# A change to a kernel

A Trainium2 kernel in raw Bass. Each change is traced through the code before it is run; then its result is given, and at the end why.

## The inputs

From the reference program:

~~~python
D_MODEL = 1024
BATCH = 1
SEQ = 256
DEPTH = 2
GRID_W = 64
CTX_LEN = 256
EPS = 1e-6
ROPE_THETA = 10000.0
NEG = -1e30
HEAD_DIM = 64
BLOCK = 128
WINDOW = 128
FOURIER_DIM = D_MODEL // 2
FOURIER_GROUPS = 4
FOURIER_GROUP_DIM = FOURIER_DIM // FOURIER_GROUPS
WIN_HEADS = (D_MODEL // 2) // HEAD_DIM
WIN_KV_HEADS = WIN_HEADS // 4
MIX_IN_DIM = FOURIER_DIM + (WIN_HEADS + 2 * WIN_KV_HEADS) * HEAD_DIM
DIFF_HEADS = D_MODEL // (2 * HEAD_DIM)
FFN_DIM = 2816
N_EXPERTS = 8
TOP_K = 2
EXPERT_DIM = 7 * D_MODEL // 2
kernel_name = "hybrid_fourier_window_diffattn_moe_dit"
_drawn_inputs = setup_inputs
def setup_inputs(seed: int = 0) -> dict:
    key = jax.random.key(seed)
    ks = jax.random.split(key, 20)
    n_even = (DEPTH + 1) // 2
    n_odd = DEPTH // 2
    f32 = jnp.float32
    def w(k, shape, fan_in, gain=1.0):
        return jax.random.normal(k, shape, f32) * (gain * fan_in ** -0.5)
    return {
        "x": jax.random.normal(ks[0], (BATCH, SEQ, D_MODEL), f32),
        "c": jax.random.normal(ks[1], (BATCH, D_MODEL), f32),
        "ctx": jax.random.normal(ks[2], (BATCH, CTX_LEN, D_MODEL), f32),
        "c_ctx": jax.random.normal(ks[3], (D_MODEL,), f32),
        "ada_w": w(ks[4], (DEPTH, D_MODEL, 6 * D_MODEL), D_MODEL, 0.5),
        "ada_b": 0.01 * jax.random.normal(ks[5], (DEPTH, 6 * D_MODEL), f32),
        "norm_g": 1.0 + 0.01 * jax.random.normal(ks[6], (DEPTH, 4, D_MODEL), f32),
        "mix_in_w": w(ks[7], (n_even, D_MODEL, MIX_IN_DIM), D_MODEL),
        "mix_out_w": w(ks[8], (n_even, D_MODEL, D_MODEL), D_MODEL),
        "win_sink": 0.5 * jax.random.normal(ks[9], (n_even, WIN_HEADS), f32),
        "diff_qkv_w": w(ks[10], (n_odd, D_MODEL, 3 * D_MODEL), D_MODEL),
        "diff_out_w": w(ks[11], (n_odd, D_MODEL, D_MODEL), D_MODEL),
        "diff_lambda": 0.1 * jax.random.normal(ks[12], (n_odd, 4, HEAD_DIM), f32),
        "diff_subln_g": 1.0 + 0.01 * jax.random.normal(ks[13], (n_odd, 2 * HEAD_DIM), f32),
        "ffn_in_w": w(ks[14], (n_even, D_MODEL, 2 * FFN_DIM), D_MODEL),
        "ffn_out_w": w(ks[15], (n_even, FFN_DIM, D_MODEL), FFN_DIM),
        "router_w": w(ks[16], (n_odd, D_MODEL, N_EXPERTS), D_MODEL),
        "expert_in_w": w(ks[17], (n_odd, N_EXPERTS, D_MODEL, 2 * EXPERT_DIM), D_MODEL),
        "expert_out_w": w(ks[18], (n_odd, N_EXPERTS, EXPERT_DIM, D_MODEL), EXPERT_DIM),
    }
def setup_inputs(seed=0):
    import zlib
    import numpy as np
    out = dict(_drawn_inputs(seed))
    spreads = {}
    factors = {'norm_g': 3.357, 'win_sink': 64.0, 'diff_subln_g': 26.904}
    for name, (base, spread) in spreads.items():
        noise = np.random.default_rng([zlib.crc32(name.encode()), seed]).standard_normal(out[name].shape)
        drawn = base * np.exp(spread * noise) if base else spread * noise
        out[name] = __import__('jax').numpy.asarray(drawn.astype(out[name].dtype))
    for name, factor in factors.items():
        out[name] = (out[name] * factor).astype(out[name].dtype)
    return out
~~~

## The kernel

This version passes the check below. Parts that the changes do not touch are left out, as marked.

~~~python
from contextlib import ExitStack
import math
import numpy as np
import concourse.bass as bass
from concourse import mybir
F32 = mybir.dt.float32
F32R = mybir.dt.float32r
I32 = mybir.dt.int32
ACT = mybir.ActivationFunctionType
ALU = mybir.AluOpType
AX_X = mybir.AxisListType.X
P = 128
D = 1024
DK = D // P
SEQ = 256
TILES = 4
XT = 2
# ... lines 18 to 22 left out
NE = 8
ED = 3584
CAP = 96
GROUP = 32
SMALL = 64
SMALL_PLACES = (1, 4, 7)
N_SMALL = len(SMALL_PLACES)
STEPS = 4
WIDTH = [1024, 1024, 1024, 512]
ROUNDS = 3
RING0 = 17
RING = 14
SCALE = HD ** -0.5
LAM_INIT = 0.8 - 0.6 * math.exp(-0.3)
RAW = 6
SPL = 3
BLK = 2048
# ... lines 40 to 44 left out
B_DOUT = B_QKV + 12
B_MOE = B_DOUT + 4
GROUPS = 6
ADA_BLOCKS = GROUPS * DK
N_RAW = B_MOE + ADA_BLOCKS
def step_blocks(kind, s_, ahead=0):
    return [(kind, s_, b, ahead) for b in range(WIDTH[s_] // (128 if kind == "in" else 256))]
HEAD = step_blocks("in", 0)
LAST = []
for s_ in range(1, STEPS):
    LAST += step_blocks("in", s_) + step_blocks("out", s_ - 1)
CYCLE = LAST + step_blocks("in", 0, 1) + step_blocks("out", STEPS - 1)
LAST = LAST + step_blocks("out", STEPS - 1)
EB = len(CYCLE)
ROUND = HEAD + CYCLE * (NE - 1) + LAST
# ... lines 60 to 77 left out
    at = 2 * (i - 6) + place - 1
    return [PE_ADA + 16 + 2 * at + n for n in range(2)] if 0 <= at < 4 else []
SUM_AT = {(4, 6): 3, (6, 6): 4, (8, 7): 5}
U0 = 16
T0 = 32
C0 = 16
U1 = 16
T_ID, T_TRI, T_ROPE, T_DFT = 0, 128, 384, 576
# ... lines 86 to 116 left out
def backbone(nc, x, c, ctx_in, c_ctx, ada_w, ada_b, norm_g, mix_in_w, mix_out_w, win_sink, diff_qkv_w,
# ... lines 118 to 120 left out
    def sb(name, shape, dt=F32):
        return stack.enter_context(nc.sbuf_tensor(name, shape, dt))
    RES = sb("residual", [P, TILES, D])
    WRAW = sb("w_raw", [P, RAW, BLK])
    ID = sb("ident", [P, P])
    CST = sb("cond_stationary", [P, DK, 32])
    MROW = sb("mod_rows", [40, 2, P])
    COL = sb("mod_cols", [P, 40])
    ACOL = sb("scale_cols", [P, 2, DK])
# ... lines 130 to 135 left out
    RSTD = sb("rstd", [P, 16])
# ... lines 137 to 141 left out
    SUMS = sb("row_sums", [P, 4])
    RL = sb("row_recip", [P, 8])
    NRL = sb("row_recip_lam", [P, 4])
    LAM = sb("lam", [P, 4])
    GSUB = sb("subln_col", [P, 2])
    CNT = sb("overflow", [1, 1], I32)
    RANK = sb("ranks", [P, 4, NE])
    PAIR = sb("rank_pairs", [P, NE, NE])
    ORD = sb("order", [1, NE], I32)
# ... lines 151 to 156 stand in the diff
    CUR = sb("cur_pa", [P, 2, XT])
    def area(*specs):
        with ExitStack() as s:
            return [s.enter_context(nc.sbuf_tensor(n, sh, dt)) for n, sh, dt in specs]
    W0 = 2 * SPL * BLK + 8192
    WHI, WLO, HT, WORK, MODB, T2 = area(("w_hi", [P, SPL, BLK], F32R), ("w_lo", [P, SPL, BLK], F32R),
                                        ("h_t", [P, 2, DK, 512], F32R), ("work", [P, 12288], F32),
                                        ("mod_buf", [P, 1536], F32), ("tables", [P, 512], F32))
    _, ASP = area(("pad_a", [P, W0 + 12288], F32), ("act_split", [P, 2, 2, 512], F32R))
    _, ZT, P1, PT1 = area(("pad_z", [P, W0 - 8192], F32), ("z_t1", [P, 2, DK, 256], F32R), ("p1", [P, 4, 512], F32),
                          ("pt1", [P, 4, 256], F32))
    _, POST2 = area(("pad_p", [P, W0 - 4096], F32), ("post2", [P, 4, D], F32))
    (WMOE, HTE, YS, PTR, YACC, ONEHOT, SIL) = area(
        ("w_moe", [P, 2 * SPL, BLK], F32), ("h_te", [P, DK, CAP], F32), ("y_split", [P, 2, D], F32R),
        ("onehot_t", [P, 2 * P], F32R), ("y_acc", [P, XT, D], F32), ("onehot", [P, XT, CAP], F32),
# ... lines 172 to 178 stand in the diff
        return ASP[:, part, k, :] if k < 2 else HT[:, part, (k - 2) % 8, :]
    def work(off, *dims):
        n = int(np.prod(dims))
        v = WORK[:, off:off + n]
        if len(dims) == 1:
            return v
        names = "abcd"[:len(dims)]
        return v.rearrange(f"p ({' '.join(names)}) -> p {' '.join(names)}",
                           **{k: d for k, d in zip(names[1:], dims[1:])})
# ... lines 188 to 206 left out
    OA = work(10240, XT, D)
    ROT1 = MODB[:, 0:512]
    XN = {0: work(5120, TILES, D), 1: work(0, TILES, D), 2: work(4096, TILES, D)}
    TF = {0: work(0, 2, 512), 1: work(4096, 2, 512), 2: work(8192, 2, 512)}
    JUNK0 = work(1024, D)
    POST = {0: (work(5120, 2, D), work(7168, D), (work(8192, D), work(10240, D)), work(9216, D)),
# ... lines 213 to 219 stand in the diff
    MT = MODB[:, 0:1024].rearrange("p (g n) -> p g n", g=2)
    PT2 = PT1.rearrange("p a b -> p (a b)").rearrange("p (u c q) -> p u c q", u=2, c=4)
# ... lines 222 to 224 left out
    UPPER, ONES, IOTA, IOTA8 = TM[:, 0:P], TM[:, P:2 * P], TM[:, 2 * P:3 * P], TM[:, 3 * P:3 * P + 16]
    mod = nc.dram_tensor("mod_scratch", [2, 2, 6 * D], F32, kind="Internal").ap()
# ... lines 227 to 233 stand in the diff
    w_landed = [sem(f"w_landed{i}") for i in range(RING0)]
    hi_done = sem("hi_done")
    lo_done = sem("lo_done")
    used = sem("used")
# ... lines 238 to 241 left out
    tab_in = sem("tab_in")
    rope_in = sem("rope_in")
# ... lines 244 to 251 stand in the diff
    cond_tr = sem("cond_tr")
    cond_rdy = sem("cond_rdy")
# ... lines 254 to 259 left out
    cols_tr = sem("cols_tr")
    cols_read = sem("cols_read")
    sq_done = sem("sq_done")
# ... lines 263 to 276 left out
    prod_done = sem("prod_done")
    post_done = sem("post_done")
    dve_chain = sem("dve_chain")
# ... lines 280 to 298 left out
    pv_done = sem("pv_done")
# ... lines 300 to 312 left out
    o_norm = sem("o_norm")
    o_tr = sem("o_tr")
# ... lines 315 to 320 stand in the diff
    e_ready = sem("e_ready")
    pos_rdy = sem("pos_rdy")
# ... lines 323 to 328 left out
    hte_ready = sem("hte_ready")
# ... lines 330 to 351 left out
    for n in range(2):
        blocks += cols512(mix_out_w[0], 0, 512 * n),
        src = mix_out_w[0, 512:1024, 512 * n:512 * n + 512].rearrange("(g j d) n -> g d j n", g=2, j=4)
# ... lines 355 to 371 left out
    raw_order = [("ada", a) for a in range(8)] + [("w", r) for r in range(5)]
# ... lines 373 to 378 left out
    for n, (kind, i) in enumerate(raw_order):
        s = n % RAW
        total[s] += 16 * (len(blocks[i]) if kind == "w" else 1)
        if kind == "w":
            slot_w[i], land_w[i] = s, total[s]
        else:
# ... lines 385 to 400 stand in the diff
        def count(top, size):
# ... lines 402 to 408 stand in the diff
        kind, s_ = ROUND[n][:2]
        w = ring(slot_of(rnd, n))
# ... lines 411 to 417 left out
    UNIT_BANK = {0: ((0, 1, 2, 3), (4, 5, 6, 7)), 1: ((0, 1, 2, 3), (4, 5, 6, 7)), 2: ((0, 1, 2, 3), (2, 3, 6, 7))}
    block = stack.enter_context(nc.Block())
    @block.sync
    def _(sp):
        sp.dma_start(MROW[0:8, 0, :], c[0].rearrange("(k p) -> k p", p=P)).then_inc(crow_in, 16)
        sp.dma_start(MROW[8:16, 0, :], c_ctx.rearrange("(k p) -> k p", p=P)).then_inc(crow_in, 16)
        sp.dma_start(ID[:], tables[:, T_ID:T_ID + P]).then_inc(crow_in, 16)
        for t in range(XT):
            sp.dma_start(RES[:, t, :], x[0, t * P:(t + 1) * P, :]).then_inc(x_in, 16)
        for n, (kind, i) in enumerate(raw_order):
            if n >= RAW:
                was, j = raw_order[n - RAW]
# ... lines 430 to 450 left out
        def fetch(rnd, e, n, order=None):
# ... lines 452 to 455 left out
            if kind == "out" and s_ < STEPS - 1:
                rows = expert_out_w[0, e, 1024 * s_ + 256 * b:1024 * s_ + 256 * b + 256, :]
                sp.dma_start(w, rows.rearrange("(p j) n -> p j n", j=2)).then_inc(done, 16)
            elif kind == "out":
                rows = expert_out_w[0, e, 1024 * s_ + 256 * b:1024 * s_ + 256 * b + 256, :]
                sp.dma_start(w, rows.rearrange("(j p) n -> p j n", p=P)).then_inc(done, 16)
            elif s_ < STEPS - 1:
                rows = expert_in_w[0, e, b * P:(b + 1) * P, :].rearrange("p (u n) -> p u n", u=2)
                sp.dma_start(w, rows[:, :, 1024 * s_:1024 * s_ + 1024]).then_inc(done, 16)
            else:
                for u in range(2):
                    rows = expert_in_w[0, e, 2 * b * P:(2 * b + 2) * P, ED * u + 1024 * s_:ED * u + ED]
                    sp.dma_start(w[:, :, u, :], rows.rearrange("(k p) n -> p k n", p=P)).then_inc(done, 16)
        def refill(rnd, e, n, turns=0):
            sp.wait_ge(used, moe_base(rnd) + turns * EB + max(n - RING + 1, 0))
            fetch(rnd, e, n)
        def experts(rnd):
# ... lines 473 to 485 stand in the diff
                for n in range(RING):
                    refill(rnd, 0, n)
            if rnd == 0:
                order = [0]
                for n in range(RING0, len(ROUND)):
                    if len(order) == 1 and ROUND[n][3]:
                        sp.wait_ge(order_rdy, 1)
                        order += [sp.value_load(ORD[0:1, j:j + 1], min_val=0, max_val=NE - 1) for j in RANK_AT[1:]]
                    sp.wait_ge(used, B_MOE + n - RING0 + 1)
# ... lines 495 to 506 left out
        with sp.If(more > 0):
            for rnd in range(1, ROUNDS):
                experts(rnd)
            sp.wait_ge(over_rdy, XT)
        sp.end_ifs()
        for t in range(XT):
            sp.wait_ge(fin_rdy, t + 1)
            sp.dma_start(out[0, t * P:(t + 1) * P, :], POST[3][2][t]).then_inc(out_done, 16)
        sp.wait_ge(out_done, 16 * XT)
    @block.gpsimd
    def _(pool):
        def bias(g):
            for c_ in range(4):
                at = 2048 * (g % 3) + 512 * c_
                src = ada_b[g // 3:g // 3 + 1, at:at + 512].broadcast_to([2, 512])
                pool.dma_start(MT[32 * c_:32 * c_ + 2, g % 2, :], src).then_inc(bias_in[g % 2], 16)
        def store(g):
            pool.wait_ge(ada_out, g + 1)
            for c_ in range(4):
                at = 2048 * (g % 3) + 512 * c_
# ... lines 527 to 549 stand in the diff
        bias(1)
        pool.wait_ge(row_tr, 1)
        bias(2)
        store(1)
        pool.wait_ge(mod_stored[1], 64)
        bias(3)
# ... lines 556 to 558 left out
        pool.wait_ge(pv_done, U0)
# ... lines 560 to 562 left out
        bias(5)
        store(4)
        store(5)
        pool.wait_ge(used, B_FFNOUT + 5)
        gate_rows(1)
        pool.wait_ge(used, B_QKV)
# ... lines 569 to 583 stand in the diff
        at = [0]
        def hi_upto(n):
            for b in range(at[0], min(n, B_MOE)):
                act.wait_ge(landed[slot_w[b]], land_w[b])
                if b >= SPL:
                    act.wait_ge(used, b - SPL + 1)
                act.activation(WHI[:, b % SPL, :], WRAW[:, slot_w[b], :], ACT.Copy).then_inc(hi_done, 1)
            at[0] = max(at[0], n)
        squared = [0]
        def sqrt(c0, n, count=D, of=None):
            act.wait_ge(*(of or (sq_done, squared[0])))
            act.activation(STD[:, c0:c0 + n], SS[:, c0:c0 + n], ACT.Sqrt, bias=EPSC[:],
                           scale=1.0 / count).then_inc(std_ready, 1)
        def square(src, junk, col):
            if squared[0]:
                act.wait_ge(sq_done, squared[0])
            squared[0] += 1
            act.activation(junk, src, ACT.Square, accum_out=SS[:, col:col + 1]).then_inc(sq_done, 1)
        def norm_hi(s, st, ahead=None):
# ... lines 603 to 664 left out
        at[0] = 1
# ... lines 666 to 804 left out
        for u in range(U1):
            p = u % 2
            act.wait_ge(p_tr, T0 + u + 1)
            if u >= 2:
                act.wait_ge(pv_done, U0 + u - 1)
            act.activation(PT2[:, p, :, :], ps[:, 4 + p, :].rearrange("p (c q) -> p c q", c=4),
                           ACT.Copy).then_inc(pt_even if p == 0 else pt_odd, 1)
# ... lines 812 to 819 left out
        output1(U1 - 1)
        sqrt(8, 8, 2 * HD, (o_raw, U1))
        act.wait_ge(lam_dve, 2)
        for b in range(4):
            act.wait_ge(o_tr, b + 1)
            act.activation(ZT[:, 0, 2 * b:2 * b + 2, :], ps[:, b, :].rearrange("p (h t) -> p h t", h=2), ACT.Copy,
# ... lines 826 to 856 stand in the diff
                J = STEPS * NE * rnd + e * STEPS
                h, q = WIDTH[s_] // 2, WIDTH[s_] // 4
                if s_:
                    act.wait_ge(used, base + e * EB + step_end(s_))
                else:
                    act.wait_ge(used, base + e * EB + 8 - ahead)
# ... lines 863 to 868 left out
            def transposed(e, s_):
                J = STEPS * NE * rnd + e * STEPS
                act.wait_ge(tr_ready, J + (s_ + 1))
                if capacity(rnd, e) == SMALL:
                    n = 4 * P if s_ < STEPS - 1 else 2 * P
                    act.activation(ACTT[:, s_ % 2, 0:n], ps[:, 5, 0:n], ACT.Copy).then_inc(actt_ready, 1)
# ... lines 875 to 886 left out
            def cycle(e, last=False):
# ... lines 888 to 891 left out
                cap = capacity(rnd, e)
                act.activation(PTR[0:cap, :], ps[0:cap, 7, 0:2 * P], ACT.Copy).then_inc(pt_done, 1)
# ... lines 894 to 896 left out
                if not last:
                    hte(NE * rnd + e + 2, capacity(rnd, 0 if rnd else e + 1))
                transposed(e, 3)
# ... lines 900 to 906 stand in the diff
                    cycle(e)
            else:
# ... lines 909 to 916 left out
        act.wait_ge(hn_done, XT)
        act.activation(STD[:, 0:1], EPSC[:], ACT.Sqrt, bias=EPSC[:], scale=1.0 / D)
        def finish(rounds, sq, std):
            for t in range(XT):
# ... lines 921 to 923 left out
                act.activation(POST[3][3], YACC[:, t, :], ACT.Square, accum_out=SS[:, 4 + t:5 + t]).then_inc(sq, 1)
# ... lines 925 to 934 left out
    def _(pe):
        def mm(out_, l, r, first, last):
            return pe.matmul(out_, l, r, start=first, stop=last, skip_group_check=True)
# ... lines 938 to 969 left out
        def linear(b, src, streams, banks, before=None, done=None, between=None):
# ... lines 971 to 1166 left out
        for st in range(2):
# ... lines 1168 to 1222 left out
        for u in range(U1):
            p = u % 2
            if u < U1 - 2:
                pe.wait_ge(exps, U0 + u + 1)
                scores1(u + 2)
            pe.wait_ge(prob_scaled, U0 + u + 1)
# ... lines 1229 to 1237 left out
        for b_ in range(4):
            for hh in range(2):
                for t in range(XT):
                    h = 2 * b_ + hh
# ... lines 1242 to 1270 stand in the diff
        def in_block(kk, w, width):
            h, q_ = width // 2, width // 4
            first, last = kk == 0, kk == DK - 1
# ... lines 1274 to 1282 left out
        def hidden(s_, m, j, tg):
            if s_ < STEPS - 1:
                x = 2 * m + j
                at = 128 * x + 32 * tg if m < 2 else 128 * (x - 4) + 96 if tg == 0 else \
                    128 * (4 + j) + 64 * (tg - 1) + 32 * (m - 2)
            else:
                x = 2 * m + j
                at = 128 * x + 32 * tg if m < 1 else 128 * (x - 2) + 96 if tg == 0 else \
                    256 + 64 * (tg - 1) + 32 * (x - 2)
            return ACTT[:, s_ % 2, at:at + GROUP]
        def out_block(s_, m, w):
            for j in range(2):
                first = s_ == 0 and m == 0 and j == 0
# ... lines 1296 to 1322 left out
        def experts(rnd):
# ... lines 1324 to 1378 left out
            def cycle(e, last=False):
                J = STEPS * NE * rnd + e * STEPS
                N = 9 * rnd + e
                at = len(ROUND) - len(LAST) if last else 8
                for n in range(at, len(ROUND) if last else 8 + EB):
# ... lines 1384 to 1396 left out
                    if kind == "out" and s_ < STEPS - 1 and b == 1:
                        pe.wait_ge(actt_ready, J + (s_ + 1))
                        if s_ == STEPS - 2 and not last:
                            pe.wait_ge(hte_ready, NE * rnd + e + 2)
                        transposes(e, s_ + 1)
                        if s_ == 0:
                            for t in range(XT):
                                cap = capacity(rnd, e)
                                ins = pe.transpose(ps[0:cap, 7, t * P:(t + 1) * P], ONEHOT[:, t, 0:cap], ID[:])
                            ins.then_inc(ptt_ready, 1)
                    if (kind, s_, b) == ("in", STEPS - 1, 3) and not last:
                        pe.wait_ge(actt_ready, J + STEPS - 1)
                        gather(NE * rnd + e + 2, capacity(rnd, 0 if rnd else e + 1))
# ... lines 1410 to 1417 stand in the diff
                    cycle(e)
            else:
# ... lines 1420 to 1433 left out
    def _(dve):
        at = [0]
        links = [0]
        def link(ins):
            links[0] += 1
            ins.then_inc(dve_chain, 1)
            dve.wait_ge(dve_chain, links[0])
# ... lines 1441 to 1446 left out
        event, squared, rstds = [0], [0], [0]
        def rstd(c0, n, count, lk=link, root=None):
            ms, std, y0, y1 = (v[:, c0:c0 + n] for v in (MS, STD, Y0, Y1))
            lk(dve.tensor_scalar(ms, SS[:, c0:c0 + n], -0.5 / count, -0.5 * EPS, ALU.mult, ALU.add))
            if root is None:
                event[0] += 1
            dve.wait_ge(*(root or (std_ready, event[0])))
            lk(dve.reciprocal(y0, std))
            if n == 1:
                lk(dve.scalar_tensor_tensor(out=y1, in0=y0, scalar=y0, in1=ms, op0=ALU.mult, op1=ALU.mult))
            else:
                lk(dve.tensor_tensor(y1, y0, y0, ALU.mult))
                lk(dve.tensor_tensor(y1, y1, ms, ALU.mult))
            lk(dve.scalar_tensor_tensor(out=RSTD[:, c0:c0 + n], in0=y1, scalar=1.5, in1=y0, op0=ALU.add, op1=ALU.mult))
        def wait_squares(n):
            squared[0] += n
            dve.wait_ge(sq_done, squared[0])
# ... lines 1464 to 1470 left out
        def modulate(s, st, mid=None, ahead=None):
# ... lines 1472 to 1493 left out
            for u in range(4):
# ... lines 1495 to 1509 left out
                elif u:
                    low(u - 1)
            if not mid:
# ... lines 1513 to 1532 stand in the diff
                                          in1=RES[:, t, :], op0=ALU.mult, op1=ALU.add))
            dve.sem_inc(post_done, 1)
        def boundary(p, first, count):
            s = p + 1
            lo_upto(first + 1)
            gates(p, count)
            for st in range(2):
                dve.wait_ge(prod_done, p + 1) if st == 0 else dve.wait_ge(used, first)
# ... lines 1541 to 1564 left out
        def rotate(dst, src, tile, heads, rot, end=None):
# ... lines 1566 to 1763 left out
        dve.wait_ge(o_raw, U1)
        sub_norm(1)
        lo_upto(B_DOUT + SPL)
        for b in range(4):
            dve.wait_ge(z_hi, 8 + U0 + b + 1)
            dve.scalar_tensor_tensor(out=ZT[:, 1, 2 * b:2 * b + 2, :],
                                     in0=ps[:, b, :].rearrange("p (h t) -> p h t", h=2), scalar=GSUB[:, 1:2],
                                     in1=ZT[:, 0, 2 * b:2 * b + 2, :].bitcast(F32), op0=ALU.mult,
# ... lines 1772 to 1798 stand in the diff
            link(dve.tensor_tensor(CD, EQ, io8, ALU.mult))
            link(dve.tensor_reduce(i_, CD, AX_X, ALU.min))
            link(dve.tensor_tensor(oh, io8, i_.broadcast_to(wide), ALU.is_equal))
        first_max(L, M1, I1, O1)
        link(dve.scalar_tensor_tensor(out=L2, in0=O1, scalar=NEG, in1=L, op0=ALU.mult, op1=ALU.add))
        first_max(L2, M2, I2, O2)
        link(dve.tensor_tensor(AS, O1, O2, ALU.add))
# ... lines 1806 to 1823 stand in the diff
            link(dve.scalar_tensor_tensor(out=key, in0=ps[:, 7, 16:24], scalar=float(NE), in1=IOTA8[:, 0:NE],
                                          op0=ALU.mult, op1=ALU.subtract))
            link(dve.tensor_scalar(key[:, 0:1], key[:, 0:1], 1e5, None, ALU.add))
            link(dve.tensor_tensor(PAIR[:], key.unsqueeze(1).broadcast_to(square_), key.unsqueeze(2).broadcast_to(square_),
                                   ALU.is_gt))
            link(dve.tensor_reduce(rank, PAIR[:], AX_X, ALU.add))
            link(dve.tensor_scalar(less, rank, NE - N_SMALL - 0.5, float(SMALL - CAP), ALU.is_gt, ALU.mult))
            link(dve.tensor_tensor(PAIR[:], rank.unsqueeze(1).broadcast_to(square_),
                                   IOTA[:, 0:NE].unsqueeze(2).broadcast_to(square_), ALU.is_equal))
            link(dve.tensor_tensor(PAIR[:], PAIR[:], IOTA[:, 0:NE].unsqueeze(1).broadcast_to(square_), ALU.mult))
            link(dve.tensor_reduce(key, PAIR[:], AX_X, ALU.add))
            link(dve.tensor_copy(ORD[:], key[0:1, :]))
            dve.sem_inc(order_rdy, 1)
        def overflow_flag():
            link(dve.tensor_tensor(RANK[:, 3, :], ps[:, 7, 16:24], RANK[:, 2, :], ALU.subtract))
            link(dve.tensor_reduce(GT[:, 0, :], RANK[:, 3, :], AX_X, ALU.max))
            link(dve.tensor_scalar(GT[:, 0, :], GT[:, 0, :], float(CAP), None, ALU.is_gt))
            link(dve.tensor_copy(CNT[0:1, 0:1], GT[0:1, 0, :]))
            dve.sem_inc(flag_rdy, 1)
        def experts(rnd):
            n0 = 9 * rnd
            def onehot(src, n, cap):
                dve.tensor_copy(CUR[:], src).then_inc(cur_done, 1)
# ... lines 1847 to 1880 left out
            if rnd:
                dve.wait_ge(gather_rdy, NE * rnd)
                if rnd == 1:
                    less = RANK[:, 2, :].unsqueeze(2).broadcast_to([P, NE, XT])
                    dve.tensor_tensor(PA[:, 0:NE, 0, :], PA[:, 0:NE, 0, :], less, ALU.subtract).then_inc(caps_taken, 1)
                    dve.wait_ge(caps_taken, 1)
                dve.tensor_scalar(PA[:, :, 0, :], PA[:, :, 0, :], -float(CAP), None, ALU.add).then_inc(cur_done, 1)
                dve.wait_ge(cur_done, 9 * rnd)
# ... lines 1889 to 1896 stand in the diff
            if not rnd:
                order[1:NE] = [dve.value_load(ORD[0:1, j:j + 1], min_val=0, max_val=NE - 1) for j in RANK_AT[1:]]
            def cycle(e, last=False):
# ... lines 1900 to 1904 left out
                if not last:
                    at = order[e + 1] if rnd == 0 else e + 1
# ... lines 1907 to 1917 left out
            else:
                for e in range(NE - 1):
                    cycle(e)
                    if e == 1:
# ... lines 1922 to 1928 stand in the diff
                accumulate(n0 + NE, i, i)
            dve.wait_ge(acc_done, (n0 + 9) * 4 + 1)
        flag = []
        experts(0)
        def finish(lk, sq, std, rdy):
            gb, _, tmp, _ = POST[3]
# ... lines 1935 to 1938 left out
            for t in range(XT):
                dve.scalar_tensor_tensor(out=tmp[t], in0=tmp[t], scalar=RSTD[:, 4 + t:5 + t], in1=RES[:, t, :],
                                         op0=ALU.mult, op1=ALU.add).then_inc(rdy, 1)
# ... lines 1942 to 1976 left out
~~~

## The check

Each version is built for the chip and then run in the instruction-level simulator with its race detector on. The run must end, and the outputs must be finite and agree with the reference within bounds. A version can fail by a data race, a semaphore race, a deadlock, NaN or inf, wrong values, a read of memory that it has not written, or a refusal by the build. The simulator fills memory that was never written with NaN and refuses most reads of bytes that still belong to an earlier tile. The race detector takes semaphore waits and drains, with what follows from them, as order. Queue order serves between TensorE's matmuls and transposes, except in the row-tile case below; on another engine it does not order a compute instruction's write after an earlier compute instruction's read, whatever the distance. It also counts as data races, when nothing orders them, two engines on one PSUM bank and 32-partition quadrant, reads included; two matmuls from different row tiles of one tiling mode into one bank and quadrant; and two Pool instructions in which different Q7 cores both read or both write the same 16 partitions, the cores being counted from each operand's start partition. A wait on an engine's compute instruction covers its earlier compute instructions. Most reads of SBUF or PSUM bytes last written under another tensor's name are refused, padding included.

## Change 1, to the kernel above

~~~diff
--- before.py
+++ after.py
@@ -151,6 +151,10 @@
     ESUM = sb("sum_cols", [P, 64])
     RW = sb("router", [P, DK, NE])
     LG = sb("logits", [P, 10, XT, NE])
+    RPROD = sb("router_products", [P, DK, NE])
+    RBIAS = sb("router_bias", [P, 2, NE])
+    FOLD = sb("quarter_sum", [P, NE])
+    PART = sb("logit_parts", [P, XT, P])
     G9 = sb("gates", [P, XT, NE + 1])
     GCUR = sb("cur_gate", [P, XT, 1])
     PA = sb("pos_assign", [P, NE + 1, 2, XT])
@@ -172,7 +176,6 @@
         ("silu_g", [P, 768], F32))
     _, XW = area(("pad_x", [P, W0 - BLK], F32), ("w_extra", [P, BLK], F32))
     _, HN = area(("pad_b", [P, W0 + 12288], F32), ("h_nat", [P, XT, D], F32))
-    _, HTF = area(("pad_c", [P, W0 + 4096], F32), ("h_tf", [P, DK, 256], F32))
     TM = RES[:, 2, 0:400]
     ACTN = RES[:, 3, 0:768]
     def act_split(part, k):
@@ -213,7 +216,8 @@
             1: (work(0, 2, D), work(2048, D), (work(11264, D), work(10240, D)), work(3072, D)),
             2: (POST2[:, 0:1, :], POST2[:, 1, :], POST2[:, 2, :], POST2[:, 3, :]),
             3: (work(4096, 1, D), work(5120, D), (work(0, D), work(1024, D)), work(2048, D))}
-    SCB, SHB, NGB = work(0, D), work(1024, D), work(2048, D)
+    HTF = work(10240, DK, 256)
+    ARW = CST[:, :, 0:NE]
     ACTT = work(10240, 2, 768)
     SPARE = work(6144, 2, BLK)
     FREED = work(0, 2, BLK)
@@ -227,7 +231,7 @@
     ps = stack.enter_context(nc.psum_tensor("ps", [P, 8, 512], F32))
     def sem(name):
         return stack.enter_context(nc.semaphore(name))
-    rows_in = [sem(f"rows_in{i}") for i in range(3)]
+    rows_in = [sem(f"rows_in{i}") for i in range(4)]
     mod_stored = [sem(f"mod_stored{i}") for i in range(GROUPS)]
     bias_in = [sem(f"bias_in{i}") for i in range(2)]
     landed = [sem(f"landed{i}") for i in range(RAW)]
@@ -244,8 +248,8 @@
     crow_in = sem("crow_in")
     small_in = sem("small_in")
     gate_in = sem("gate_in")
+    last_gate_in = sem("last_gate_in")
     lam_in = sem("lam_in")
-    moe_in = sem("moe_in")
     tm_in = sem("tm_in")
     out_done = sem("out_done")
     crow_silu = sem("crow_silu")
@@ -315,6 +319,13 @@
     hn_done = sem("hn_done")
     h_tr = sem("h_tr")
     h_evac = sem("h_evac")
+    router_cols = sem("router_cols")
+    bias_rdy = sem("bias_rdy")
+    parts_rdy = sem("parts_rdy")
+    parts_evac = sem("parts_evac")
+    x_scaled = sem("x_scaled")
+    hte_first = sem("hte_first")
+    counts_rdy = sem("counts_rdy")
     logits_rdy = sem("logits_rdy")
     assign_rdy = sem("assign_rdy")
     d_ready = sem("d_ready")
@@ -385,16 +396,16 @@
             slot_a[i], land_a[i] = s, total[s]
     def moe_base(rnd):
         return B_MOE + NE * EB * rnd
+    LATER = [0, 1] + list(range(4, 4 + RAW + 2 * SPL))
+    assert len(LATER) == RING
     def slot_of(rnd, n):
-        return n % (RING if rnd else RING0)
+        return LATER[n % RING] if rnd else n % RING0
     def ring(r):
-        if r < 2:
-            return SPARE[:, r, :]
-        if r < 2 + RAW:
-            return WRAW[:, (N_RAW + r - 2) % RAW, :]
-        if r < RING:
-            return WMOE[:, r - 2 - RAW, :]
-        return XW[:] if r == RING else FREED[:, r - RING - 1, :]
+        if r < 4:
+            return SPARE[:, r, :] if r < 2 else FREED[:, r - 2, :]
+        if r < 4 + RAW:
+            return WRAW[:, (N_RAW + r - 4) % RAW, :]
+        return WMOE[:, r - 4 - RAW, :] if r < RING0 - 1 else XW[:]
     def moe_parts(n):
         return 2 if ROUND[n][:2] == ("in", STEPS - 1) else 1
     def moe_landed(rnd, e, n):
@@ -402,7 +413,7 @@
             return sum(16 * moe_parts(m) for m in range(n % size, top, size))
         if rnd == 0:
             return count(n + 1, RING0)
-        first = sum(16 * moe_parts(m) for m in range(n % RING, len(ROUND), RING0))
+        first = sum(16 * moe_parts(m) for m in range(slot_of(rnd, n), len(ROUND), RING0))
         return first + (rnd - 1) * count(len(ROUND), RING) + \
             e * (count(8 + 2 * EB, RING) - count(8 + EB, RING)) + count(n + 1, RING)
     def moe_view(rnd, n):
@@ -473,13 +484,15 @@
             if rnd == 0:
                 sp.wait_ge(scores, U0 + U1)
                 for n in range(RING0):
-                    if 2 <= n < 2 + RAW:
-                        was, j = raw_order[N_RAW - RAW + n - 2]
+                    if n == 2:
+                        sp.wait_ge(pv_done, U0 + U1)
+                    elif 4 <= n < 4 + RAW:
+                        was, j = raw_order[N_RAW - RAW + n - 4]
                         assert was == "w"
                         sp.wait_ge(lo_done, j + 1)
-                    elif n == 2 + RAW:
+                    elif n == 4 + RAW:
                         sp.wait_ge(used, B_MOE)
-                    elif n == RING:
+                    elif n == RING0 - 1:
                         sp.wait_ge(hn_done, XT)
                     fetch(0, 0, n)
             else:
@@ -527,23 +540,23 @@
                 pool.dma_start(mod[g // 3, :, at:at + 512],
                                MT[32 * c_:32 * c_ + 2, g % 2, :]).then_inc(mod_stored[g], 16)
         def mod_rows(s):
-            layer, piece, gi = [None, (0, 3, 2), (1, 0, 0)][s]
-            if s == 2:
-                pool.wait_ge(cols_tr, 1)
+            layer, piece, gi = [None, (0, 3, 2), (1, 0, 0), (1, 3, 2)][s]
+            if s >= 2:
+                pool.wait_ge(cols_tr, s - 1)
             src = norm_g[layer, gi].rearrange("(k p) -> k p", p=P)
             pool.dma_start(MROW[32:40, s % 2, :], src).then_inc(rows_in[s], 16)
-            for g in ((1, 2) if s == 1 else (3,)):
+            for g in [None, (1, 2), (3,), (4, 5)][s]:
                 pool.wait_ge(mod_stored[g], 64)
-            for st in range(2):
+            for st in range(2 if s < 3 else 1):
                 src = mod[layer, st, piece * D:(piece + 2) * D].rearrange("(k p) -> k p", p=P)
                 pool.dma_start(MROW[16 * st:16 * st + 16, s % 2, :], src).then_inc(rows_in[s], 16)
         def gate_rows(p):
             layer, piece, gi = [(0, 2, 1), (0, 5, 3), (1, 2, 1), (1, 5, 3)][p]
-            gb, ngb = POST[p][0], POST[p][1]
+            gb, ngb, rows = POST[p][0], POST[p][1], gate_in if p < 3 else last_gate_in
             for st in range(gb.shape[1]):
                 src = mod[layer, st:st + 1, piece * D:(piece + 1) * D]
-                pool.dma_start(gb[:, st, :], src.broadcast_to([P, D])).then_inc(gate_in, 16)
-            pool.dma_start(ngb, norm_g[layer, gi:gi + 1, :].broadcast_to([P, D])).then_inc(gate_in, 16)
+                pool.dma_start(gb[:, st, :], src.broadcast_to([P, D])).then_inc(rows, 16)
+            pool.dma_start(ngb, norm_g[layer, gi:gi + 1, :].broadcast_to([P, D])).then_inc(rows, 16)
         pool.dma_start(MROW[32:40, 0, :], norm_g[0, 0].rearrange("(k p) -> k p", p=P)).then_inc(rows_in[0], 16)
         pool.wait_ge(mt_zero, 1)
         bias(0)
@@ -569,15 +582,10 @@
         pool.dma_start(ROPE, tables[:, T_ROPE:T_ROPE + 192]).then_inc(rope_in, 16)
         lam_row = diff_lambda.rearrange("a b d -> a (b d)")
         pool.dma_start(T2[:, 0:256], lam_row.broadcast_to([P, 256])).then_inc(lam_in, 16)
-        for g in (4, 5):
-            pool.wait_ge(mod_stored[g], 64)
+        mod_rows(3)
         pool.wait_ge(pv_done, U0 + U1)
         gate_rows(2)
-        pool.dma_start(SCB, mod[1, 0:1, 4 * D:5 * D].broadcast_to([P, D])).then_inc(moe_in, 16)
-        pool.dma_start(SHB, mod[1, 0:1, 3 * D:4 * D].broadcast_to([P, D])).then_inc(moe_in, 16)
-        pool.dma_start(NGB, norm_g[1, 2:3, :].broadcast_to([P, D])).then_inc(moe_in, 16)
         pool.dma_start(TM, tables[:, T_MOE:T_MOE + 400]).then_inc(tm_in, 16)
-        pool.wait_ge(logits_rdy, 1)
         gate_rows(3)
     @block.scalar
     def _(act):
@@ -826,31 +834,39 @@
                            scale=GSUB[:, 1:2]).then_inc(z_hi, 1)
         hi_upto(B_DOUT + 2 + SPL)
         act.activation(STD[:, 12:13], EPSC[:], ACT.Sqrt)
+        def logit_parts(t):
+            act.wait_ge(parts_rdy, t + 1)
+            act.activation(PART[:, t, :], ps[:, 6, P * t:P * t + P], ACT.Copy).then_inc(parts_evac, 1)
         for t in range(XT):
             act.wait_ge(prod_done, 3) if t == 0 else act.wait_ge(used, B_MOE)
             square_products(2, (t,))
             sqrt(t, 1)
-        for t in range(XT):
+            if t == 1:
+                for b in range(2):
+                    act.wait_ge(h_tr, b + 1)
+                    act.activation(HTF[:, 4 * b:4 * b + 4, 0:P], ps[:, 4 + b, :].rearrange("p (k t) -> p k t", k=4),
+                                   ACT.Copy).then_inc(h_evac, 1)
+                logit_parts(0)
             act.wait_ge(post_done, 9 + t)
             square(RES[:, t, :], POST[2][3], 4 + t)
-        sqrt(4, 2)
-        for b in range(4):
-            act.wait_ge(h_tr, b + 1)
-            act.activation(HTF[:, 4 * (b % 2):4 * (b % 2) + 4, P * (b // 2):P * (b // 2) + P],
-                           ps[:, b, :].rearrange("p (k t) -> p k t", k=4), ACT.Copy).then_inc(h_evac, 1)
+            sqrt(4 + t, 1)
+        logit_parts(1)
+        act.wait_ge(x_scaled, 1)
+        for t in range(XT):
+            act.activation(HN[:, t, :], RES[:, t, :], ACT.Copy, scale=RSTD[:, 4 + t:5 + t]).then_inc(hn_done, 1)
         act.wait_ge(d_ready, 1)
         act.activation(LG[:, 9, :, 0:1], LG[:, 9, :, 1:2], ACT.Exp).then_inc(e_ready, 1)
         def experts(rnd):
             base = moe_base(rnd)
-            def hte(n, cap):
+            def hte(n, cap, first=False):
                 act.wait_ge(gather_rdy, n)
-                if cap == SMALL:
-                    act.activation(HTE[:, :, 0:SMALL], ps[:, 5, :].rearrange("p (k s) -> p k s", k=DK),
-                                   ACT.Copy).then_inc(hte_ready, 1)
-                    return
-                act.activation(HTE[:, 0:5, :], ps[:, 5, 0:5 * CAP].rearrange("p (k s) -> p k s", k=5), ACT.Copy)
-                act.activation(HTE[:, 5:8, :], ps[:, 6, 0:3 * CAP].rearrange("p (k s) -> p k s", k=3),
-                               ACT.Copy).then_inc(hte_ready, 1)
+                for k in range(DK):
+                    bank, at = (5, k) if k < 5 or cap == SMALL else (6, k - 5)
+                    ins = act.activation(HTE[:, k, 0:cap], ps[:, bank, at * cap:(at + 1) * cap], ACT.Identity,
+                                         bias=COL[:, k:k + 1], scale=ACOL[:, 0, k:k + 1])
+                    if first and k < DK - 1:
+                        ins.then_inc(hte_first, 1)
+                ins.then_inc(hte_ready, 1)
             def step_end(s_):
                 return 8 + max(n for n, x in enumerate(LAST) if x[:2] == ("in", s_)) + 1
             def silu(e, s_, ahead=0):
@@ -900,7 +916,7 @@
                 if not last:
                     silu(e + 1, 0, len(step_blocks("out", STEPS - 1)))
                 yhi(e, last)
-            hte(NE * rnd + 1, CAP)
+            hte(NE * rnd + 1, CAP, rnd == 0)
             silu(0, 0)
             if rnd:
                 with act.Fori(0, NE - 1) as e:
@@ -1242,29 +1258,44 @@
                     ins = pe.transpose(ps[:, b_, hh * 256 + t * P:hh * 256 + t * P + P],
                                        OA[:, t, h * P:(h + 1) * P], ID[:])
             ins.then_inc(o_tr, 1)
+        pe.wait_ge(rows_in[3], 32)
+        pe.transpose(ps[:, 7, 0:40], MROW[0:40, 1, :], ID[0:40, 0:40]).then_inc(cols_tr, 1)
         pe.wait_ge(z_lo, 12 + U0)
         linear(B_DOUT, ZT, [range(2)], range(0, 8, 2))
         linear(B_DOUT + 2, ZT, [(0,), (1,)], range(1, 8, 2), done=True)
-        pe.wait_ge(small_in, 32)
-        for t in range(XT):
-            pe.wait_ge(hn_done, t + 1)
+        def x_transposes(t, bank):
+            pe.wait_ge(post_done, 9 + t)
             for k in range(DK):
-                ins = pe.transpose(ps[:, 2 * t + k // 4, (k % 4) * P:(k % 4 + 1) * P],
-                                   HN[:, t, k * P:(k + 1) * P], ID[:])
+                ins = pe.transpose(ps[:, bank + k // 4, (k % 4) * P:(k % 4 + 1) * P], RES[:, t, k * P:(k + 1) * P], ID[:])
                 if k % 4 == 3:
                     ins.then_inc(h_tr, 1)
+        def router_parts(t):
             for k in range(DK):
-                pe.wait_ge(h_evac, 2 * t + k // 4 + 1)
-                ins = mm(ps[:, 4, t * NE:(t + 1) * NE], HTF[:, k, t * P:(t + 1) * P], RW[:, k, :], k == 0, k == DK - 1)
-        ins.then_inc(logits_rdy, 1)
+                if k % 4 == 0:
+                    pe.wait_ge(h_evac, 2 * t + k // 4 + 1)
+                q = GROUP * (k % 4)
+                ins = mm(ps[q:q + GROUP, 6, P * t:P * t + P], CST[:, k, :], HTF[:, k, P * t:P * t + P], k < 4, k >= 4)
+            ins.then_inc(parts_rdy, 1)
+        def fold(t):
+            pe.wait_ge(parts_evac, t + 1)
+            return mm(ps[:, 7, 64 + NE * t:64 + NE * t + NE], PART[:, t, :], FOLD[:], True, True)
+        pe.wait_ge(router_cols, 1)
+        pe.wait_ge(tm_in, 16)
+        mm(ps[:, 7, 96:96 + NE], ONES, RBIAS[:, 0, :], True, True).then_inc(bias_rdy, 1)
+        x_transposes(0, 4)
+        router_parts(0)
+        fold(0)
+        x_transposes(1, 0)
+        router_parts(1)
+        fold(1).then_inc(logits_rdy, 1)
         pe.wait_ge(assign_rdy, 1)
-        pe.wait_ge(tm_in, 16)
         A0, A1 = LG[:, 6, 0, :], LG[:, 6, 1, :]
         mm(ps[:, 7, 0:8], UPPER, A0, True, True)
-        mm(ps[:, 7, 8:16], ONES, A0, True, False)
-        mm(ps[:, 7, 8:16], UPPER, A1, False, True)
+        mm(ps[:, 7, 8:16], UPPER, A1, True, False)
+        mm(ps[:, 7, 8:16], ONES, A0, False, True).then_inc(pos_rdy, 1)
         mm(ps[:, 7, 16:24], ONES, A0, True, False)
-        mm(ps[:, 7, 16:24], ONES, A1, False, True).then_inc(pos_rdy, 1)
+        mm(ps[:, 7, 16:24], ONES, A1, False, True).then_inc(counts_rdy, 1)
+        pe.wait_ge(hn_done, XT)
         QUARTERS = [(1, 0), (1, 1), (2, 0), (2, 1)]
         def group(tg):
             return slice(GROUP * tg, GROUP * tg + GROUP)
@@ -1410,8 +1441,11 @@
             if rnd:
                 pe.wait_ge(acc_done, 36 * rnd + 1)
             gather(NE * rnd + 1, CAP)
-            pe.wait_ge(hte_ready, NE * rnd + 1)
+            if rnd:
+                pe.wait_ge(hte_ready, NE * rnd + 1)
             for n in range(8):
+                if rnd == 0:
+                    pe.wait_ge(*((hte_first, n + 1) if n < DK - 1 else (hte_ready, 1)))
                 product(0, n, STEPS * NE * rnd, CAP)
             if rnd:
                 with pe.Fori(0, NE - 1) as e:
@@ -1513,20 +1547,20 @@
                 low(3)
         def gates(p, count):
             gb, ngb = POST[p][0], POST[p][1]
-            dve.wait_ge(gate_in, count)
+            dve.wait_ge(gate_in if p < 3 else last_gate_in, count)
             for st in range(gb.shape[1]):
                 link(dve.tensor_tensor(gb[:, st, :], gb[:, st, :], ngb, ALU.mult))
         def gated(p, t):
             gb, _, tmp, _ = POST[p]
             return dve.tensor_tensor(tmp[t % 2].rearrange("p (a b) -> p a b", a=2), ps[:, 2 * t:2 * t + 2, :],
                                      gb[:, t // 2, :].rearrange("p (a b) -> p a b", a=2), ALU.mult)
-        def scaled_update(t):
+        def gated_product(t):
             gb, _, tmp, _ = POST[2]
-            link(dve.scalar_tensor_tensor(out=tmp.rearrange("p (a b) -> p a b", a=2), in0=ps[:, 2 * t:2 * t + 2, :],
-                                          scalar=RSTD[:, t:t + 1],
-                                          in1=gb[:, t // 2, :].rearrange("p (a b) -> p a b", a=2),
-                                          op0=ALU.mult, op1=ALU.mult))
-            link(dve.tensor_tensor(RES[:, t, :], RES[:, t, :], tmp, ALU.add))
+            link(dve.tensor_tensor(tmp.rearrange("p (a b) -> p a b", a=2), ps[:, 2 * t:2 * t + 2, :],
+                                   gb[:, 0, :].rearrange("p (a b) -> p a b", a=2), ALU.mult))
+        def last_update(t):
+            link(dve.scalar_tensor_tensor(out=RES[:, t, :], in0=POST[2][2], scalar=RSTD[:, t:t + 1],
+                                          in1=RES[:, t, :], op0=ALU.mult, op1=ALU.add))
             dve.sem_inc(post_done, 1)
         def update(p, t):
             link(dve.scalar_tensor_tensor(out=RES[:, t, :], in0=POST[p][2][t % 2], scalar=RSTD[:, t:t + 1],
@@ -1772,27 +1806,48 @@
                                      op1=ALU.subtract).then_inc(z_lo, 1)
         lo_upto(B_DOUT + 2 + SPL)
         gates(2, 128)
-        dve.wait_ge(moe_in, 48)
-        link(dve.scalar_tensor_tensor(out=SCB, in0=SCB, scalar=1.0, in1=NGB, op0=ALU.add, op1=ALU.mult))
-        for t in range(XT):
+        dve.wait_ge(cols_tr, 4)
+        link(dve.tensor_copy(COL[:], ps[:, 7, 0:40]))
+        link(dve.scalar_tensor_tensor(out=ACOL[:, 0, :], in0=COL[:, DK:2 * DK], scalar=1.0, in1=COL[:, 32:40],
+                                      op0=ALU.add, op1=ALU.mult))
+        dve.wait_ge(small_in, 32)
+        link(dve.tensor_tensor(ARW, RW[:], ACOL[:, 0, :].unsqueeze(2).broadcast_to([P, DK, NE]), ALU.mult))
+        link(dve.tensor_tensor(RPROD[:], RW[:], COL[:, 0:DK].unsqueeze(2).broadcast_to([P, DK, NE]), ALU.mult))
+        link(dve.tensor_reduce(RBIAS[:, 0, :], RPROD.rearrange("p k e -> p e k"), AX_X, ALU.add))
+        link(dve.tensor_reduce(FOLD[:], ID.rearrange("p (q e) -> p e q", q=4)[:, 0:NE, :], AX_X, ALU.add))
+        dve.sem_inc(router_cols, 1)
+        link(dve.memset(G9[:], 0.0))
+        link(dve.memset(PA[:], 0.0))
+        def rows_in_turn(t):
+            dve.wait_ge(prod_done, 3) if t == 0 else dve.wait_ge(used, B_MOE)
+            gated_product(t)
             wait_squares(1)
             rstd(t, 1, D)
-            scaled_update(t)
-        wait_squares(2)
-        rstd(4, 2, D)
-        for t in range(XT):
-            link(dve.scalar_tensor_tensor(out=HN[:, t, :], in0=RES[:, t, :], scalar=RSTD[:, 4 + t:5 + t], in1=SCB,
-                                          op0=ALU.mult, op1=ALU.mult))
-            dve.tensor_tensor(HN[:, t, :], HN[:, t, :], SHB, ALU.add).then_inc(hn_done, 1)
-        dve.wait_ge(logits_rdy, 1)
-        dve.wait_ge(tm_in, 16)
+            last_update(t)
+        rows_in_turn(0)
+        dve.wait_ge(bias_rdy, 1)
+        link(dve.tensor_copy(RBIAS[:, 1, :], ps[:, 7, 96:96 + NE]))
+        event[0] += 1
+        squared[0] += 1
+        rows_in_turn(1)
+        for b in range(2):
+            if b:
+                wait_squares(1)
+                rstd(4, 2, D)
+                dve.sem_inc(x_scaled, 1)
+            dve.wait_ge(h_tr, XT + b + 1)
+            dve.tensor_copy(HTF[:, 4 * b:4 * b + 4, P:2 * P], ps[:, b, :].rearrange("p (k t) -> p k t", k=4)
+                            ).then_inc(h_evac, 1)
         L, EQ, CD, O1, L2, O2, AS = (LG[:, n, :, :] for n in range(7))
         M1, M2, I1, I2 = (LG[:, 7, :, 2 * n:2 * n + 1] for n in range(4))
         GT, GA, GB = LG[:, 8, :, 0:1], LG[:, 8, :, 1:2], LG[:, 8, :, 2:3]
         EX, DF = LG[:, 9, :, 0:1], LG[:, 9, :, 1:2]
         io8 = IOTA8.rearrange("p (t e) -> p t e", t=2)
         wide = [P, XT, NE]
-        link(dve.tensor_copy(L, ps[:, 4, 0:16].rearrange("p (t e) -> p t e", t=2)))
+        dve.wait_ge(logits_rdy, 1)
+        for t in range(XT):
+            link(dve.scalar_tensor_tensor(out=L[:, t, :], in0=ps[:, 7, 64 + NE * t:64 + NE * t + NE],
+                                          scalar=RSTD[:, 4 + t:5 + t], in1=RBIAS[:, 1, :], op0=ALU.mult, op1=ALU.add))
         def first_max(lg, m, i_, oh):
             link(dve.tensor_reduce(m, lg, AX_X, ALU.max))
             link(dve.tensor_tensor(EQ, lg, m.broadcast_to(wide), ALU.is_equal))
@@ -1806,18 +1861,17 @@
         dve.sem_inc(assign_rdy, 1)
         link(dve.tensor_tensor(DF, M2, M1, ALU.subtract))
         dve.sem_inc(d_ready, 1)
-        dve.wait_ge(e_ready, 1)
-        link(dve.tensor_scalar(GT, EX, 1.0, None, ALU.add))
-        link(dve.reciprocal(GA, GT))
-        link(dve.tensor_tensor(GB, GA, EX, ALU.mult))
-        link(dve.tensor_tensor(EQ, O1, GA.broadcast_to(wide), ALU.mult))
-        link(dve.tensor_tensor(CD, O2, GB.broadcast_to(wide), ALU.mult))
-        link(dve.memset(G9[:], 0.0))
-        link(dve.tensor_tensor(G9[:, :, 1:], EQ, CD, ALU.add))
-        link(dve.memset(PA[:], 0.0))
+        link(dve.tensor_copy(PA[:, 0:NE, 1, :], AS.rearrange("p t e -> p e t")))
         dve.wait_ge(pos_rdy, 1)
         link(dve.tensor_copy(PA[:, 0:NE, 0, :], ps[:, 7, 0:16].rearrange("p (t e) -> p e t", t=2)))
-        link(dve.tensor_copy(PA[:, 0:NE, 1, :], AS.rearrange("p t e -> p e t")))
+        def expert_gates():
+            dve.wait_ge(e_ready, 1)
+            link(dve.tensor_scalar(GT, EX, 1.0, None, ALU.add))
+            link(dve.reciprocal(GA, GT))
+            link(dve.tensor_tensor(GB, GA, EX, ALU.mult))
+            link(dve.tensor_tensor(EQ, O1, GA.broadcast_to(wide), ALU.mult))
+            link(dve.tensor_tensor(CD, O2, GB.broadcast_to(wide), ALU.mult))
+            link(dve.tensor_tensor(G9[:, :, 1:], EQ, CD, ALU.add))
         def expert_order():
             square_ = [P, NE, NE]
             key, rank, less = (RANK[:, n, :] for n in range(3))
@@ -1889,8 +1943,10 @@
             onehot(PA[:, 0, :, :], 9 * rnd + 1, CAP)
             order = list(range(NE + 1))
             if not rnd:
+                dve.wait_ge(counts_rdy, 1)
                 expert_order()
                 overflow_flag()
+                expert_gates()
                 dve.memset(YACC[:], 0.0).then_inc(acc_done, 1)
             dve.memset(PTR[:].bitcast(F32), 0.0)
             dve.memset(YS[:].bitcast(F32), 0.0).then_inc(y_lo, 1)
@@ -1922,7 +1978,7 @@
                         flag.append(dve.value_load(CNT[0:1, 0:1], min_val=0, max_val=1))
             cycle(NE - 1, True)
             if not rnd:
-                gates(3, 160)
+                gates(3, 32)
             gate(n0 + NE, order[NE - 1] + 1 if rnd == 0 else NE)
             ylo(NE - 1)
             for i in range(4):
~~~

### Trace

1. Hunks, in order.
 - New SBUF tensors RPROD, RBIAS, FOLD, PART.
 - HTF moves from pad_c to work(10240, DK, 256); SCB/SHB/NGB go; ARW aliases CST[:, :, 0:NE].
 - rows_in grows to 4; moe_in is replaced by last_gate_in; seven semaphores are added.
 - Ring order: slots 0-1 SPARE, 2-3 FREED, 4-9 WRAW, 10-15 WMOE, 16 XW; LATER maps later rounds.
 - Sync: prefetch gates are renumbered, with pv_done at n == 2.
 - Pool: mod_rows(3) is added; gate_rows(3) loses its logits_rdy wait.
 - ACT: HTF evacuation for tile 0, PART copies, HN scaling, hte with bias and scale.
 - PE: column transpose into bank 7, bias matmul, transposes of RES into banks 4-5 then 0-1, router parts in bank 6, folds in bank 7, separate pos_rdy and counts_rdy.
 - DVE: column setup, rows_in_turn, logits, late expert_gates, gates(3, 32).

2. Ring. LATER = [0, 1, 4..15], 14 entries = RING. Round 1, n = 0 takes slot 0; n = 2 takes slot 4 = WRAW; n = 13 takes slot 15 = WMOE 5. `first` now counts by slot_of(rnd, n) over RING0, so each landed count follows its physical slot. Agrees.

3. Bytes, in floats from the area start. W0 = 20480. WORK spans 20480..32768. FREED is work 0..4096, SPARE 6144..10240, HTF 10240..12288, and POST[3] rows are 4096..6144. These are disjoint. HTF overlays OA, which PE reads up to o_tr; ACT writes HTF only after h_tr, which follows those transposes on PE. ACTT overlays HTF too; its writes, the copies in `transposed`, follow the experts' matmuls, long after router_parts(1). Other uses of work 0..6144 at the end of attention are partly left out.

4. POST2 is 16384..20480 and XW is 18432..20480. Is POST2 free when slot 16 is fetched? Sync waits `hn_done, XT`. ACT issues those after x_scaled, which follows last_update(1) and all the squares. Ordered.

5. Row counts. mod_rows(3): 16 for norm_g and 16 for one stream, so `rows_in[3], 32` fits. It waits cols_tr 2, the transpose that read MROW slot 1. Rows 16:32 keep finite data from s = 1. Groups 4 and 5 cover 3D..5D. gate_in: 48 + 48 + 32 = 128; last_gate_in: 16 + 16 = 32. Both fit.

6. STD and squares. The ACT order of std_ready is STD 0, 4, 1, 5. DVE waits for event 1, skips one by hand, waits 3, then 4. Squares go 1, skip, 3, 4. No mismatch.

7. Router arithmetic. Block k uses quadrant k % 4 of bank 6; start is set for k = 0..3 and clear for 4..7. The Trainium skill's PSUM page says first_mm clears bits per bank and written quadrant, so the four groups are independent. CST columns 8..31 hold old values, but FOLD is nonzero only where p % 32 < 8, so they drop out. Logit = RSTD × fold + RBIAS[:, 1], which equals the modulated product.

8. Does fold(0) write bank 7 only after every earlier reader? The bias matmul writes cols 96:104 and raises bias_rdy. DVE runs `rows_in_turn(0)`, which ends with sem_inc(post_done) = 9, and only then `link(dve.tensor_copy(RBIAS[:, 1, :], ps[:, 7, 96:96 + NE]))`. PE waits post_done 9, transposes, waits h_evac 1 and 2, forms the parts, waits parts_evac 1 and writes ps[:, 7, 64:72]. The ACT side of that chain shows waits on used, sq_done, h_tr and parts_rdy; none printed comes from a DVE instruction after post_done 9. The copy sits after that increment, so nothing printed orders it before fold(0). Same bank, same four quadrants, TensorE write against VectorE read. Long latency on the PE side is not an order.

9. Which wait could still close it? The copy's own increment goes to dve_chain, which PE does not wait on in the printed lines. PE next waits post_done 10 in x_transposes(1, 0), after fold(0). Not closed. The body of square_products is left out, so this one keeps a small reservation.

10. The split counts. PE issues `mm(ps[:, 7, 8:16], ONES, A0, False, True).then_inc(pos_rdy, 1)` and, with no wait, both matmuls into ps[:, 7, 16:24], raising counts_rdy. DVE does `dve.wait_ge(pos_rdy, 1)` and copies ps[:, 7, 0:16] into PA. A wait on pos_rdy covers the matmuls up to 8:16, not the two later ones. counts_rdy is awaited only inside experts(0), after this copy and the onehot. So DVE reads bank 7 while two PE writes to bank 7, quadrants 0-3, are unordered with it. Columns are disjoint, but the Trainium skill's PSUM page makes the collision a matter of bank × quadrant and asks for guarding by bank. Every line involved is printed. Before the change pos_rdy sat on the last of these matmuls, so the read followed them all.

11. gated_product(0) reads banks 0-1 on `prod_done, 3`, before wait_squares(1). The removed scaled_update read them after the squares and rstd. ACT starts square_products(2, (0,)) on that same prod_done 3. If that left-out body reads the products in PSUM, as its name suggests, ACT and DVE reads share a bank with no order. The source line is not printed, so this stays probable.

12. Remaining places. x_transposes(1, 0) overwrites banks 0-1 after post_done 10, which follows DVE's read of tile 0. ACT reads bank 6 in logit_parts(0), and fold(0) waits parts_evac before router_parts(1) rewrites that bank. HN waits for x_scaled; gather follows `hn_done, XT`. hte_first rises to 7 and hte_ready to 1, matching the eight product waits. No cycle of waits appears.

13. Weighing. Counts, shapes and arithmetic hold. Step 10 is a bank conflict with no semaphore between the sides on any schedule; step 8 is a second and earlier one of the same kind, and step 11 a probable third. Data would probably come out right, but the detector should report unordered accesses to one PSUM bank. Forecast: a data race, on bank 7 if not already on banks 0-1.

Verdict before the run: it fails with a data race (chance of passing: 8 in 100).

### Result

The version failed with a data race.

~~~text
PsumBankConflict: PSUM bank conflict (core 0): Activation READ(ps) and the earlier DVE READ(ps) both use PSUM bank 0, partitions 0-31, and nothing orders them: the earlier instruction is DVE instruction #606 and engine Activation is only synchronized with DVE instructions through #596.
Prior Instruction I-19588 : DVE TensorTensor wait:S[prod_done]>=3 out=[dt.float32@post2_set+2048:[[4096, 128], [1, 1024]]] in=[dt.float32@ps_set:[[4096, 128], [1, 1024]], dt.float32@post2_set:[[4096, 128], [1, 1024]]] op=AluOpType.mult  update:S[dve_chain]++1
Current Instruction I-4412 : ACT Activation wait:S[sq_done]>=20 out=[dt.float32@post2_set+3072:[[4096, 128], [1, 1024]], dt.float32@sumsq_set:[[16, 128], [1, 1]]] in=[dt.float32@ps_set:[[4096, 128], [1, 1024]], 0, 1, 0] func=ActivationFunctionType.Square  update:S[sq_done]++1
~~~

## Trying a fix

Step 11 found this: DVE #606 is `gated_product(0)`, started by `prod_done` 3, and I-4412 is the ACT square reading bank 0 too, its `sq_done` 20 unrelated to that read. ACT knows DVE only through #596. Steps 8 and 10 name two more bank 7 overlaps, also mended.

~~~diff
--- before.py
+++ after.py
@@ -1285,4 +1285,5 @@
         x_transposes(0, 4)
         router_parts(0)
+        pe.wait_ge(router_cols, 2)
         fold(0)
         x_transposes(1, 0)
@@ -1821,6 +1822,6 @@
         def rows_in_turn(t):
             dve.wait_ge(prod_done, 3) if t == 0 else dve.wait_ge(used, B_MOE)
+            wait_squares(1)
             gated_product(t)
-            wait_squares(1)
             rstd(t, 1, D)
             last_update(t)
@@ -1828,4 +1829,5 @@
         dve.wait_ge(bias_rdy, 1)
         link(dve.tensor_copy(RBIAS[:, 1, :], ps[:, 7, 96:96 + NE]))
+        dve.sem_inc(router_cols, 1)
         event[0] += 1
         squared[0] += 1
@@ -1863,5 +1865,5 @@
         dve.sem_inc(d_ready, 1)
         link(dve.tensor_copy(PA[:, 0:NE, 1, :], AS.rearrange("p t e -> p e t")))
-        dve.wait_ge(pos_rdy, 1)
+        dve.wait_ge(counts_rdy, 1)
         link(dve.tensor_copy(PA[:, 0:NE, 0, :], ps[:, 7, 0:16].rearrange("p (t e) -> p e t", t=2)))
         def expert_gates():
~~~

The product now follows the square that reads the same banks, with the square counts unchanged. `fold(0)` waits for the bias copy, whose `bias_rdy` was raised earlier on PE, so no cycle forms. The position copy follows the last count matmul. The second `router_cols` increment comes after PE's first wait. What remains is a hidden fault in the new ring order or the moved `HTF`, whose earlier users are partly unprinted. Chance of passing: 76 in 100.

The patched version passed the check.

The pass confirms that the patched order satisfies the check; the patched version was not run on a chip. The second hunk, in `rows_in_turn`, cures the reported fault and gives up the overlap of tile products and squares that the change had opened. The two bank 7 repairs were not tested alone: one keeps the bias copy's place, while `counts_rdy` gives up the early position copy that the split count matmuls allowed.

## Why change 1 failed

The deciding rule is in the Trainium skill's PSUM page and in the check: two engines on one bank and quadrant collide, reads included. Before the change, `wait_squares(1)` stood before `scaled_update(t)`, so DVE read the products only after ACT's square of the same banks had completed. The page measured ScalarE read with VectorE read raising `PSUM_COLLISION`, with mostly wrong data for colliding readers. A chip could meet the same fault when the two overlap in time (not run).

The trace in hindsight. The forecast was right. Step 11 names the reported pair; it called it "probable" because the body of `square_products` is left out, and the message settles that doubt. Step 13 lists it last, yet in DVE's program it comes first, before the RBIAS copy. Step 13 is also wrong to expect that the data would probably come out right: where two reads of one bank and quadrant overlap on a chip, the data read is mostly wrong. The failing run stopped before steps 8 and 10 could be tested. The patched version mended both together with step 11, so its pass neither confirms nor refutes them; on the printed lines both pairs were unordered. Step 7's quadrants, step 5's 128 and 32 and step 2's slots recount correctly.

To carry over. When a PSUM read is moved ahead of a wait on another engine's semaphore, check whether that wait kept the two engines' reads of one bank and quadrant apart; waiting for the matmul alone lets both readers start together.
